# A change to a kernel

A Trainium2 kernel in raw Bass. Each change is traced through the code before it is run; then its result is given, and at the end why.

## The inputs

From the reference program:

~~~python
D_MODEL = 1024
BATCH = 1
SEQ = 256
DEPTH = 2
N_EVEN = (DEPTH + 1) // 2
N_ODD = DEPTH // 2
N_SUB = 3
RMS_EPS = 1e-6
FFN_RES = 0.5
D_FF = ((8 * D_MODEL // 3 + 127) // 128) * 128
POOL_WINDOWS = (2, 4, 8, 16)
POOL_GROUPS = len(POOL_WINDOWS)
POOL_DIM = D_MODEL // 2
POOL_GROUP_DIM = POOL_DIM // POOL_GROUPS
D_SSM = D_MODEL
SSD_HEADDIM = 64
SSD_HEADS = D_SSM // SSD_HEADDIM
SSD_GROUPS = 2
D_STATE = 128
CONV_K = 4
CONV_DIM = D_SSM + 2 * SSD_GROUPS * D_STATE
SSD_CHUNK = 128
IN_AB = POOL_DIM + D_SSM + CONV_DIM + SSD_HEADS
OUT_AB = POOL_DIM + D_SSM
MLA_HEADS = 16
QK_NOPE = 64
QK_ROPE = 32
V_DIM = 64
Q_LORA = 768
KV_LORA = 256
IN_MLA = Q_LORA + KV_LORA + QK_ROPE
ROPE_THETA = 10000.0
Q_BLOCK = 128
DEPTH_2 = 1
MEM_LEN = 256
HEAD_DIM = 64
N_HEADS = D_MODEL // HEAD_DIM
N_KV_GROUPS = 4
HEADS_PER_GROUP = N_HEADS // N_KV_GROUPS
CMP_BLOCK = 32
CMP_STRIDE = 16
SEL_BLOCK = 64
SEL_TOP_N = 16
WINDOW = 512
SEL_Q_CHUNK = 16
CONV_CH = D_MODEL
CONV_WIDTH = 31
def setup_inputs(seed=0):
    out = dict(first_inputs(seed))
    for name, value in second_inputs(seed + 1).items():
        if name != "x":
            out[name + "_2"] = value
    return out
def setup_inputs(seed=0):
    import zlib
    import numpy as np
    out = dict(_drawn_inputs(seed))
    spreads = {}
    factors = {'pool_scale': 6.117,
     'ssd_conv_b': 7.591,
     'ssd_d': 8.0,
     'ssd_norm_g': 4.305,
     'mla_q_norm_g': 8.0,
     'mla_kv_norm_g': 8.0,
     'norm_mix_g_2': 6.385,
     'conv_dw_b_2': 11.392,
     'conv_ln_g_2': 23.351,
     'conv_ln_b_2': 21.917,
     'cmp_pos_2': 3.568,
     'norm_x_g_2': 168.146,
     'norm_ffn_g_2': 11.502,
     'final_norm_g_2': 22.836}
    for name, (base, spread) in spreads.items():
        noise = np.random.default_rng([zlib.crc32(name.encode()), seed]).standard_normal(out[name].shape)
        drawn = base * np.exp(spread * noise) if base else spread * noise
        out[name] = __import__('jax').numpy.asarray(drawn.astype(out[name].dtype))
    for name, factor in factors.items():
        out[name] = (out[name] * factor).astype(out[name].dtype)
    return out
~~~

## The kernel

This version passes the check below. Parts that the changes do not touch are left out, as marked.

~~~python
from contextlib import ExitStack
import math
import numpy as np
import concourse.bass as bass
from concourse import mybir
F32 = mybir.dt.float32
F32R = mybir.dt.float32r
I32 = mybir.dt.int32
ALU = mybir.AluOpType
ACT = mybir.ActivationFunctionType
AX = mybir.AxisListType.X
P = 128
D = 1024
L = 256
QT = L // P
KT = D // P
FF = 2816
FT = FF // P
FG = FT // 2
EPS = 1e-6
NEG = -1e30
BLK = 1024
RING = 6
MODC = 512
N_MOD = 2 * 9 * D // MODC
HEADS = 16
# ... lines 27 to 41 left out
SML, NSML = offsets(SMALL)
# ... lines 43 to 45 left out
def build(nc, a):
    n_stream = N_BLOCKS
    ctx = ExitStack()
    with ctx:
        def sb(name, shape, dt=F32):
            return ctx.enter_context(nc.sbuf_tensor(name, shape, dt))
        def sem(name):
            return ctx.enter_context(nc.semaphore(name))
        class Count:
            def __init__(self, name):
                self.sem, self.n = sem(name), 0
            def up(self, by=1):
                self.n += by
                return by
# ... lines 60 to 66 left out
        act_s = sb("act_s", [P, 2, 512])
        g_hi = sb("g_hi", [P, 2, L], F32R)
        g_lo = sb("g_lo", [P, 2, L], F32R)
        cols = sb("cols", [P, NCOL])
        small = sb("small", [P, NSML])
        cst = sb("cst", [P, NCST])
        modc = sb("modc", [P, 144])
        sg = sb("sg", [P, 8])
        grow = sb("grow", [P, D])
        cb = sb("cb", [P, KT, 32])
        biasc = sb("biasc", [P, QT, 16, HEADS])
# ... lines 78 to 84 stand in the diff
        def col(name, i=0, n=1):
            return cols[:, COL[name][0] + i:COL[name][0] + i + n]
        def cs(name, lo=0, hi=None, rows=P):
            s, e = CST[name]
            return cst[0:rows, s + lo:(e if hi is None else s + hi)]
        def sm(name, lo=0, hi=None, rows=slice(0, P)):
            s, e = SML[name]
            return small[rows, s + lo:(e if hi is None else s + hi)]
        def ar(at, *shape, parts=slice(0, P)):
            n = int(np.prod(shape))
            assert at + n <= AW, (at, shape)
            v = arena[parts, at:at + n]
# ... lines 97 to 99 left out
                return v.rearrange("p (a b c) -> p a b c", b=shape[1], c=shape[2])
            return v
        ident = cs("ident")
# ... lines 103 to 109 stand in the diff
        diag_made, row_summed, row_kept = sem("gate_diagonal_made"), sem("gate_row_summed"), sem("gate_row_kept")
# ... lines 111 to 116 stand in the diff
        def split_hi(act, h):
            s = h % RING
            act.wait_ge(landed[s], 16 * (h // RING + 1))
            if h >= RING:
                act.wait_ge(used, h - (RING - 1))
            E.activation(w_hi[:, s, :], raw[:, s, :], ACT.Copy).then_inc(hi_done, 1)
        def split_lo(dve, h):
            s = h % RING
# ... lines 125 to 128 left out
        def next_split():
# ... lines 130 to 134 left out
            def _(act):
                split_hi(act, h)
            @block.vector
            def _(dve):
                split_lo(dve, h)
            for work in meanwhile:
                work()
        owed = [0]
        def pay_splits():
            while owed[0]:
                owed[0] -= 1
                next_split()
# ... lines 147 to 152 stand in the diff
                    sp.wait_ge(lo_done, i * RING + (s - RING + 1))
                    sp.dma_start(raw[:, s, :], a["stream"][bass.ds(i * RING + s, 1), :, :]
                                 .rearrange("a p n -> p (a n)")).then_inc(landed[s], 16)
            for h in range(n_stream // RING * RING, n_stream):
                sp.wait_ge(lo_done, h - RING + 1)
                sp.dma_start(raw[:, h % RING, :], a["stream"][h, :, :]).then_inc(landed[h % RING], 16)
        oh = ar(0, 512, parts=slice(0, 33))
        ohd = ar(512, 512, parts=slice(0, 32))
        relx = ar(1024, 16, parts=slice(0, 33))
        @block.gpsimd
        def _(pool):
# ... lines 164 to 191 stand in the diff
            dve.wait_ge(mod_used, c * 2 + 2)
            if not first:
                dve.wait_ge(mod_cols, c)
            VE.tensor_copy(modp, ps[6][:, :]).then_inc(mod_kept, 1)
        def mod_turn(pe, c, first=False):
            pe.wait_ge(mod_kept, c + 1)
            if not first:
                pe.wait_ge(mod_added, c)
            for j in range(4):
                last = TE.matmul(ps[7][:, j:j + 1], modp[:, j * P:(j + 1) * P], cs("sel"), start=True, stop=True)
            last.then_inc(mod_cols, 1)
        def mod_add(dve, c):
            dve.wait_ge(mod_cols, c + 1)
            sl = slice(c * 4, c * 4 + 4) if isinstance(c, int) else bass.ds(c * 4, 4)
            bl = slice(COL["mod_b"][0] + c * 4, COL["mod_b"][0] + c * 4 + 4) if isinstance(c, int) \
                else bass.ds(c * 4 + COL["mod_b"][0], 4)
# ... lines 208 to 215 stand in the diff
        def _(dve):
            dve.wait_ge(A.sem, A.n)
            VE.tensor_copy(cb[:, :, :], st[:, 0:8].unsqueeze(2).to_broadcast([P, KT, 32])).then_inc(V.sem, V.up())
        def bias_tables():
            @block.tensor
            def _(pe):
                pe.wait_ge(V.sem, V.n)
                pe.wait_ge(G.sem, G.n)
                pe.wait_ge(inputs.sem, inputs.n)
                TE.matmul(ps[0][0:16, :], relx, oh, start=True, stop=True).then_inc(T.sem, T.up())
                for q in range(QT):
# ... lines 227 to 263 stand in the diff
                    dve.wait_ge(first_in.sem, first_in.n)
                mod_keep(dve, c, first=c == 0)
            @block.tensor
            def _(pe):
                mod_turn(pe, c, first=c == 0)
# ... lines 269 to 307 stand in the diff
                @block.scalar
                def _(act):
                    act.wait_ge(V.sem, V.n)
                    act.wait_ge(A.sem, A.n)
                    for q in range(QT):
                        for s, (b, e) in enumerate(segs):
                            E.activation(dst(q)[:, b:e], src(q)[:, b:e], ACT.Square,
                                           accum_out=st[:, q * n + s:q * n + s + 1]).then_inc(A.sem, A.up())
                @block.vector
                def _(dve):
                    dve.wait_ge(A.sem, A.n)
                    for q in range(QT):
                        for s, (b, e) in enumerate(segs):
                            i = q * n + s
                            VE.tensor_scalar(st[:, 8 + i:9 + i], st[:, i:i + 1], 1.0 / (e - b), EPS,
                                               ALU.mult, ALU.add).then_inc(V.sem, V.up())
                @block.gpsimd
                def _(pool):
                    pool.wait_ge(V.sem, V.n)
                    GE.tensor_tensor(st[:, 16:16 + 2 * n], st[:, 8:8 + 2 * n],
                                       st[:, 60:61].to_broadcast([P, 2 * n]), ALU.pow).then_inc(G.sem, G.up())
                @block.vector
                def _(dve):
                    dve.wait_ge(G.sem, G.n)
                    for q in range(QT):
                        for s, (b, e) in enumerate(segs):
                            i = q * n + s
                            VE.tensor_scalar(dst(q)[:, b:e], src(q)[:, b:e], st[:, 16 + i:17 + i], None, ALU.mult).then_inc(V.sem, V.up())
                        for f in range(2):
                            src_ready[q, f] = V.n
                src = dst
            def pair_slot(kt):
                return (tmp if kt < 4 else act_s)[:, (kt // 2) % 2, :]
            entry = (V.n, A.n)
# ... lines 342 to 345 left out
            def transpose_tile(kt):
                @block.tensor
# ... lines 348 to 353 stand in the diff
                    if kt >= 4 and prior % 2 == 1:
                        pe.wait_ge(A.sem, emptied[prior])
                    for q in range(QT):
                        pe.wait_ge(V.sem, src_ready[q, kt // 4])
                        last = TE.transpose(bank_of(kt)[:, q * P:(q + 1) * P], src(q)[:, kt * P:(kt + 1) * P], ident)
                    last.then_inc(T.sem, T.up())
                turned_at[kt] = T.n
            def empty_tile(kt):
                bank, slot = bank_of(kt)[:, 0:L], pair_slot(kt)[:, (kt % 2) * L:(kt % 2 + 1) * L]
                if kt % 2 == 0:
                    @block.vector
# ... lines 365 to 370 stand in the diff
                            VE.tensor_scalar(slot, bank, scale(kt), None, ALU.mult).then_inc(V.sem, V.up())
                        else:
                            VE.tensor_scalar(slot, bank, scale(kt), shift(kt), ALU.mult, ALU.add).then_inc(V.sem, V.up())
                    emptied[kt] = V.n
                else:
                    @block.scalar
                    def _(act):
                        act.wait_ge(T.sem, turned_at[kt])
                        act.wait_ge(V.sem, entry[0])
                        if scale is None:
                            E.activation(slot, bank, ACT.Copy).then_inc(A.sem, A.up())
                        elif shift is None:
                            E.activation(slot, bank, ACT.Copy, scale=scale(kt)).then_inc(A.sem, A.up())
                        else:
                            E.activation(slot, bank, ACT.Identity, scale=scale(kt), bias=shift(kt)).then_inc(A.sem, A.up())
# ... lines 386 to 390 left out
                def _(act):
                    act.wait_ge(V.sem, emptied[kt])
                    act.wait_ge(A.sem, emptied[kt + 1])
                    E.activation(hi2, src2, ACT.Copy).then_inc(A.sem, A.up())
# ... lines 395 to 400 left out
                def _(dve):
                    dve.wait_ge(A.sem, hi_step[kt])
                    VE.tensor_tensor(lo2, src2, hi2.bitcast(F32), ALU.subtract).then_inc(V.sem, V.up())
# ... lines 404 to 417 left out
            def _(act):
                act.wait_ge(V.sem, V.n)
                act.wait_ge(T.sem, T.n)
                act.wait_ge(used, blocks["pe"])
                E.activation(t_hi[:, kt:kt + n, :].rearrange("p a b -> p (a b)"), src, ACT.Copy).then_inc(A.sem, A.up())
            @block.vector
            def _(dve):
                dve.wait_ge(A.sem, A.n)
                VE.tensor_tensor(t_lo[:, kt:kt + n, :].rearrange("p a b -> p (a b)"), src,
                                   t_hi[:, kt:kt + n, :].rearrange("p a b -> p (a b)").bitcast(F32), ALU.subtract).then_inc(V.sem, V.up())
# ... lines 428 to 459 left out
        def rows_product(n_kt, width, kt0=0, kind=None, put_off=False, chained=False):
# ... lines 461 to 507 left out
                    def _(pe):
                        gate_products(pe)
                    @block.scalar
                    def _(act):
                        gate_keep(act, kind)
# ... lines 513 to 536 left out
            def _(act):
                act.wait_ge(T.sem, T.n)
                act.wait_ge(used, blocks["pe"])
                act.wait_ge(V.sem, V.n)
                E.activation(tmp[0:n, 0, 0:L], bank[0:n, 0:L], ACT.Copy).then_inc(A.sem, A.up())
# ... lines 542 to 556 left out
            def _(pe):
                pe.wait_ge(A.sem, A.n)
                for q in range(QT):
                    last = TE.transpose(bank[:, q * n:(q + 1) * n], tmp[0:n, 0, q * P:(q + 1) * P], ident[0:n, 0:n])
                last.then_inc(T.sem, T.up())
# ... lines 562 to 593 left out
        def mod_first(c):
# ... lines 595 to 601 left out
        def ffn(call, n_mod, mod0, residual):
# ... lines 603 to 609 left out
            def pe_body(pe, i, first, last_body, mod):
# ... lines 611 to 631 left out
                if last_body:
                    for q in range(QT):
                        qs = slice(q * P, (q + 1) * P)
                        for t in range(2):
# ... lines 636 to 639 left out
                            for f in range(2):
                                fs = slice(f * 512, (f + 1) * 512)
# ... lines 642 to 651 left out
                for t in range(2):
# ... lines 653 to 655 left out
                    for q in range(QT):
                        qs = slice(q * P, (q + 1) * P)
                        for f in range(2):
                            fs = slice(f * 512, (f + 1) * 512)
# ... lines 660 to 687 left out
            def act_body(act, i, static, mod, more):
# ... lines 689 to 722 left out
            def emit(lo, hi, mod_of):
                loop = hi - lo > 1
                @block.tensor
                def _(pe):
# ... lines 727 to 729 left out
                    if loop:
                        with pe.Fori(lo, hi) as i:
                            pe_body(pe, i, False, False, mod_of(i))
                    else:
                        pe_body(pe, lo, lo == 0, lo == FG - 1, mod_of(lo))
                @block.scalar
                def _(act):
                    if loop:
                        with act.Fori(lo, hi) as i:
                            act_body(act, i, False, mod_of(i), True)
                    else:
                        m = mod_of(lo)
                        act_body(act, lo, True, m, m is not None and lo + 1 < n_mod)
                @block.vector
                def _(dve):
                    if loop:
                        with dve.Fori(lo, hi) as i:
                            dve_body(dve, i, False, mod_of(i))
                    else:
                        dve_body(dve, lo, True, mod_of(lo))
# ... lines 750 to 753 left out
            if n_mod:
                blocks["hi"] = h0 + RING
# ... lines 756 to 779 left out
        def add_residual(kind):
            for q in range(QT):
                @block.vector
                def _(dve):
# ... lines 784 to 790 left out
                    if kind is not None:
# ... lines 792 to 795 left out
                    for f in range(2):
                        fs = slice(f * 512, (f + 1) * 512)
                        if kind is not None:
                            dve.wait_ge(V.sem, V.n - 1)
                            VE.tensor_tensor(x[:, q, fs], x[:, q, fs], product[:, f, :], ALU.add).then_inc(V.sem, V.up())
# ... lines 801 to 808 stand in the diff
                def _(dve):
                    dve.wait_ge(T.sem, T.n)
                    dve.wait_ge(used, blocks["pe"])
                    dve.wait_ge(A.sem, A.n)
                    dve.wait_ge(mod_added, (max(sh, sc) + 8) // 4)
# ... lines 814 to 826 stand in the diff
        xc = ar(3108, 12, L)
        up = ar(6180, 4, 272)
        zt = ar(7268, QT, D)
        xdt, xde = ar(0, QT, D), ar(2048, D)
# ... lines 831 to 835 left out
        flat = {id(v): ar(s0 + 32 * k, 32) for k, v in enumerate((dtr, dtm, dte, dtu, dtv, adt, acs, eacs))}
# ... lines 837 to 841 left out
        def _(pool):
            pool.wait_ge(T.sem, T.n)
            pool.wait_ge(used, blocks["pe"])
            GE.memset(xb[:, :, 0:3], 0.0).then_inc(G.sem, G.up())
            GE.memset(up[:, :, 0:16], 0.0).then_inc(G.sem, G.up())
        def step_sizes():
            narrow_turn(16, ps[7])
            @block.vector
            def _(dve):
                dve.wait_ge(T.sem, T.n)
                dve.wait_ge(used, blocks["pe"])
                for q in range(QT):
                    VE.tensor_tensor(dtr[:, q, :], ps[7][:, q * 16:(q + 1) * 16], rowv[:, 0:16], ALU.add).then_inc(V.sem, V.up())
# ... lines 855 to 860 left out
            def _(act):
                act.wait_ge(V.sem, V.n)
                E.activation(dte, dtu, ACT.Exp).then_inc(A.sem, A.up())
                E.activation(alog, rowv[:, 16:32], ACT.Exp).then_inc(A.sem, A.up())
            @block.vector
            def _(dve):
                dve.wait_ge(A.sem, A.n)
                VE.tensor_scalar(dtu, dte, 1.0, None, ALU.add).then_inc(V.sem, V.up())
            @block.scalar
            def _(act):
                act.wait_ge(V.sem, V.n)
                E.activation(dtv, dtu, ACT.Ln).then_inc(A.sem, A.up())
# ... lines 873 to 887 left out
        def evac_xbc(pair, bank):
            dst = xb[:, 2 * pair:2 * pair + 2, 3:259] if pair < 6 else up[:, 2 * pair - 12:2 * pair - 10, 16:272]
            @block.scalar
            def _(act):
                act.wait_ge(T.sem, T.n)
                act.wait_ge(used, blocks["pe"])
                act.wait_ge(V.sem, V.n)
                E.activation(dst, bank[:, :].rearrange("p (a b) -> p a b", b=L), ACT.Copy).then_inc(A.sem, A.up())
# ... lines 896 to 898 left out
            def _(dve):
                dve.wait_ge(A.sem, A.n)
                dve.wait_ge(G.sem, G.n)
                for k in range(4):
                    for tl in (2 * pair, 2 * pair + 1):
# ... lines 904 to 906 left out
                        else:
                            VE.scalar_tensor_tensor(out=xc[:, tl, :], in0=xb[:, tl, k:k + L],
                                                      scalar=col("conv_w", 12 * k + tl), in1=xc[:, tl, :],
                                                      op0=ALU.mult, op1=ALU.add).then_inc(V.sem, V.up())
# ... lines 911 to 913 left out
            def _(act):
                act.wait_ge(V.sem, V.n)
                E.activation(xc[:, 2 * pair:2 * pair + 2, :], xc[:, 2 * pair:2 * pair + 2, :], ACT.Silu).then_inc(A.sem, A.up())
# ... lines 917 to 923 left out
        def window_step():
# ... lines 925 to 927 left out
            def _(dve):
                if step == 0:
                    dve.wait_ge(A.sem, A.n)
                    dve.wait_ge(G.sem, G.n)
                if step < 7:
                    dve.wait_ge(V.sem, V.n)
                for g, win in enumerate(windows):
# ... lines 935 to 937 left out
                    if step < 4 and w_ < win:
                        cur = up[:, g, :] if step == 0 else win_buf[g][1 - step % 2]
                        VE.tensor_tensor(win_buf[g][step % 2][:, 2 * w_:272], cur[:, 2 * w_:272],
                                           cur[:, w_:272 - w_], ALU.add).then_inc(V.sem, V.up())
                    elif step == 4:
                        VE.tensor_scalar(out[:, 16:272], total[:, 16:272], 1.0 / win, None, ALU.mult).then_inc(V.sem, V.up())
                    elif step == 5:
# ... lines 945 to 950 stand in the diff
        while win_at[0] < 7:
            window_step()
# ... lines 953 to 957 left out
        def _(pe):
            pe.wait_ge(V.sem, V.n)
            for c in range(QT):
# ... lines 961 to 966 stand in the diff
        @block.vector
        def _(dve):
# ... lines 969 to 974 left out
            for g in range(4):
                VE.tensor_scalar(tmp[:, g // 2, (g % 2) * L:(g % 2 + 1) * L],
                                   ps[4 + g // 2][:, (g % 2) * L:(g % 2 + 1) * L], col("pool_scale", g), None, ALU.mult).then_inc(V.sem, V.up())
# ... lines 978 to 996 left out
                def _(act):
                    act.wait_ge(V.sem, V.n)
                    E.activation(dend, dend, ACT.Exp).then_inc(A.sem, A.up())
                    E.activation(eacs, acs, ACT.Exp).then_inc(A.sem, A.up())
            if n % 2 == 0 and n < 4:
                @block.vector
                def _(dve):
                    dve.wait_ge(T.sem, T.n)
                    dve.wait_ge(used, blocks["pe"])
                    VE.tensor_copy(xs[:, q, t0 * P:(t0 + 4) * P], bank[:, :]).then_inc(V.sem, V.up())
# ... lines 1007 to 1070 left out
            def _(act):
                act.wait_ge(V.sem, less_at[n])
                E.activation(decay[:, n % 2, :], decay[:, n % 2, :], ACT.Exp).then_inc(A.sem, A.up())
# ... lines 1074 to 1076 left out
        for n in range(-1, 8):
# ... lines 1078 to 1083 left out
                def _(pe):
                    for g_ in range(2):
                        last = TE.matmul(ps[4 + g_][:, :], xc[:, 10 + g_, P:2 * P], state[:, g_ * 512:(g_ + 1) * 512],
                                         start=True, stop=True)
                    last.then_inc(T.sem, T.up())
# ... lines 1089 to 1108 left out
            def _(dve):
# ... lines 1110 to 1121 left out
                if n in (4, 5):
                    dve.wait_ge(V.sem, gone_at[n])
                    VE.tensor_tensor(ys[:, 1, gs], ys[:, 1, gs], act_s[:, n % 2, :], ALU.add).then_inc(V.sem, V.up())
                    dve.wait_ge(T.sem, y_at[3])
                    VE.tensor_tensor(ys[:, 0, gs], ys[:, 0, gs], ps[n % 2][:, :], ALU.add).then_inc(V.sem, V.up())
# ... lines 1127 to 1131 left out
        def _(dve):
            dve.wait_ge(V.sem, V.n)
            for g in range(2):
                dve.wait_ge(T.sem, y_at[5 + 2 * g])
                VE.tensor_tensor(ys[:, 1, g * 512:(g + 1) * 512], ys[:, 1, g * 512:(g + 1) * 512], ps[2 + g][:, :],
                                   ALU.add).then_inc(V.sem, V.up())
            for g in range(2):
                dve.wait_ge(V.sem, V.n - 1)
                VE.tensor_tensor(ys[:, 1, g * 512:(g + 1) * 512], ys[:, 1, g * 512:(g + 1) * 512],
                                   zt[:, 1, g * 512:(g + 1) * 512], ALU.mult).then_inc(V.sem, V.up())
        turn(lambda q: ys[:, q, :], KT, [(0, 512), (512, 1024)], lambda k: col("ssd_norm", k), None,
             dst=lambda q: xs[:, q, :])
        rows_product(12, D, kind=(mod_at(0, 5), 1.0), put_off=True)
        add_residual((mod_at(0, 5), 1.0))
        mod_first(PRE + FG)
        norm_x(lambda k, n: col("norm_g", 16 + k, n), (mod_at(0, 6), mod_at(0, 7)))
        ffn(1, FG, PRE + FG, (mod_at(0, 8), 0.5))
        mod_first(PRE + 2 * FG)
        norm_x(lambda k, n: col("norm_g", 24 + k, n), (mod_at(1, 0), mod_at(1, 1)))
        ffn(2, N_MOD - PRE - 2 * FG, PRE + 2 * FG, (mod_at(1, 2), 0.5))
        def attention(n, spans, dk, scores, values, dv, out, scale, bias, prepare=None, v0=0):
            at = [0]
            for kts in spans:
                at.append(at[-1] + P * len(kts))
            width = at[-1]
            prep_done, prep_free, exp_done, sc_free, pt_done, pt_evac, out_done = {}, {}, {}, {}, {}, {}, {}
            s_used, pv_done = {}, {}
            start = (V.n, A.n)
            for step in range(n + 3):
                h = step
                if prepare is not None and h < n:
                    prepare(h, prep_done, prep_free, start)
                h = step - 1
                if 0 <= h < n:
# ... lines 1166 to 1180 left out
                    def _(dve):
                        dve.wait_ge(T.sem, prep_free[h])
                        if bias is None:
                            VE.tensor_scalar(sl, bank[:, 0:width], scale, None, ALU.mult).then_inc(V.sem, V.up())
# ... lines 1185 to 1214 left out
                    def _(act):
                        act.wait_ge(T.sem, s_used[h])
                        E.activation(tmp[:, h % 2, 0:width], pbank[:, 0:width], ACT.Copy).then_inc(A.sem, A.up())
                        pt_evac[h] = A.n
# ... lines 1219 to 1253 left out
        def _(dve):
# ... lines 1255 to 1257 left out
            TWO_PI = 2 * math.pi
            parts, rest = [], TWO_PI
# ... lines 1260 to 1284 left out
        def _(act):
            act.wait_ge(V.sem, V.n)
            E.activation(sinr, ang, ACT.Sin).then_inc(A.sem, A.up())
            E.activation(cosr, rnd, ACT.Sin).then_inc(A.sem, A.up())
# ... lines 1289 to 1301 left out
        rows_product(KT, D, put_off=True)
# ... lines 1303 to 1322 left out
        rows_product(6, D, put_off=True)
# ... lines 1324 to 1332 left out
        def _(dve):
            dve.wait_ge(A.sem, A.n)
            for q in range(QT):
                q3 = qm[:, q, :].rearrange("p (h d) -> p h d", d=96)
                rope(dve, None, q3[:, :, 64:96], q, HEADS, q3[:, :, 64:80], q3[:, :, 80:96])
        for part in range(2):
            rows_product(2, D, kt0=6, chained=True, put_off=True)
            def keep_kv(q):
                for f in range(2):
                    src = ps[2 * q + f][:, :].rearrange("p (h d) -> p h d", d=P)
# ... lines 1343 to 1378 left out
        rows_product(KT, D, kind=(mod_at(1, 5), 1.0), put_off=True)
# ... lines 1380 to 1382 left out
        def norm_rows(gain):
            @block.gpsimd
            def _(pool):
                pool.wait_ge(V.sem, V.n)
                pool.dma_start(grow[:, :], a[gain][0:1, :].to_broadcast([P, D])).then_inc(later.sem, later.up(16))
            for q in range(QT):
                @block.scalar
                def _(act):
# ... lines 1391 to 1393 left out
                    for f in range(2):
                        fs = slice(f * 512, (f + 1) * 512)
                        act.wait_ge(V.sem, x_ready[q, f])
                        E.activation(ar(XN, QT, D)[:, q, fs], x[:, q, fs], ACT.Square, scale=1.0 / 32,
                                       accum_out=st[:, 2 * q + f:2 * q + f + 1]).then_inc(A.sem, A.up())
# ... lines 1399 to 1406 left out
                def _(dve):
                    dve.wait_ge(G.sem, G.n)
                    dve.wait_ge(later.sem, later.n)
                    for f in range(2):
                        fs = slice(f * 512, (f + 1) * 512)
# ... lines 1412 to 1450 left out
            def _(act):
                act.wait_ge(T.sem, T.n)
                act.wait_ge(used, blocks["pe"])
                act.wait_ge(V.sem, cin_step.get(pair - 2, cin_at))
                E.activation(s, bank[:, L:2 * L], ACT.Sigmoid).then_inc(A.sem, A.up())
            @block.vector
            def _(dve):
                dve.wait_ge(A.sem, A.n)
                VE.tensor_tensor(cin[:, pair, 30:286], bank[:, 0:L], s, ALU.mult).then_inc(V.sem, V.up())
# ... lines 1460 to 1463 left out
                def _(act):
                    act.wait_ge(T.sem, T.n)
                    act.wait_ge(used, blocks["pe"])
                    E.activation(gates[:, :, :].rearrange("p a b -> p (a b)"), ps[7][:, 0:96], ACT.Sigmoid).then_inc(A.sem, A.up())
# ... lines 1468 to 1486 left out
        def _(pool):
            pool.wait_ge(V.sem, V.n)
            pool.wait_ge(A.sem, A.n)
            GE.memset(act_s[:, :, :], 0.0).then_inc(G.sem, G.up())
        def evac_cmp_in(pair, bank):
            b3 = bank[:, :].rearrange("p (a b) -> p a b", b=L)
            dst = cmp_in[pair]
            @block.scalar
            def _(act):
                act.wait_ge(T.sem, T.n)
                act.wait_ge(used, blocks["pe"])
                for half in range(2):
                    src = b3[64 * half:64 * half + 64]
# ... lines 1500 to 1516 left out
                def _(act):
                    act.wait_ge(T.sem, T.n)
                    act.wait_ge(used, blocks["pe"])
                    E.activation(dst[:, 2 * pair:2 * pair + 2, :].rearrange("p a b -> p (a b)"), bank[:, :],
                                   ACT.Copy).then_inc(A.sem, A.up())
# ... lines 1522 to 1526 left out
        for kind in range(2):
            src = cmp_in[kind]
# ... lines 1529 to 1589 left out
        for _i in range(5):
# ... lines 1591 to 1596 left out
        rows_product(KT, D, chained=True, put_off=True)
# ... lines 1598 to 1621 left out
        def _(act):
            act.wait_ge(V.sem, V.n)
            E.activation(square, cv, ACT.Square).then_inc(A.sem, A.up())
# ... lines 1625 to 1650 left out
        def _(act):
            act.wait_ge(V.sem, V.n)
            E.activation(pn, pn, ACT.Exp).then_inc(A.sem, A.up())
# ... lines 1654 to 1669 left out
            def _(dve):
                dve.wait_ge(T.sem, T.n)
                dve.wait_ge(used, blocks["pe"])
                VE.tensor_scalar(rstd, ps[7][:, 0:L], 1.0 / D, EPS, ALU.mult, ALU.add).then_inc(V.sem, V.up())
            @block.scalar
            def _(act):
                act.wait_ge(V.sem, V.n)
                E.activation(rstd, rstd, ACT.Sqrt).then_inc(A.sem, A.up())
            @block.vector
            def _(dve):
                dve.wait_ge(A.sem, A.n)
                VE.reciprocal(rstd, rstd).then_inc(V.sem, V.up())
                dve.wait_ge(V.sem, V.n)
                VE.tensor_tensor(cv, cv, rstd.unsqueeze(1).to_broadcast([P, KT, L]), ALU.mult).then_inc(V.sem, V.up())
            @block.scalar
            def _(act):
                act.wait_ge(V.sem, V.n)
                for k in range(KT):
                    E.activation(cv[:, k, :], cv[:, k, :], ACT.Silu, scale=col("ln_g", k), bias=col("ln_b", k)).then_inc(A.sem, A.up())
# ... lines 1689 to 1697 left out
            def _(act):
                act.wait_ge(T.sem, T.n)
                act.wait_ge(used, blocks["pe"])
                act.wait_ge(V.sem, V.n)
                E.activation(tmp[:, 1, :], ps[6][:, :], ACT.Copy).then_inc(A.sem, A.up())
# ... lines 1703 to 1725 left out
        rows_product(KT, D, chained=True)
# ... lines 1727 to 1742 left out
        def _(dve):
# ... lines 1744 to 1746 left out
            for q in range(QT):
                for f in range(2):
                    fs = slice(f * 512, (f + 1) * 512)
# ... lines 1750 to 1766 left out
        def _(dve):
            dve.wait_ge(biasld.sem, biasld.n)
# ... lines 1769 to 1788 left out
        rows_product(KT, D, put_off=True)
        kx, vx, qx, ox = ar(2048, KT, L), ar(4096, QT, D), ar(6144, KT, L), ar(8192, QT, D)
        @block.tensor
        def _(pe):
            pe.wait_ge(later.sem, later.n)
# ... lines 1794 to 1797 left out
        rows_product(KT, D, put_off=True)
# ... lines 1799 to 1811 left out
        rows_product(KT, D, put_off=True)
# ... lines 1813 to 1817 left out
        def _(sp):
            sp.wait_ge(V.sem, V.n)
            sp.dma_start(a["out"].rearrange("(q p) d -> p q d", p=P), x[:, :, :]).then_inc(stored.sem, stored.up(16))
            sp.wait_ge(stored.sem, stored.n)
# ... lines 1822 to 1841 left out
def pack_stream(i):
    ab, mi, w = i["ab_w_in"][0], i["mla_w_in"][0], i["w_in_2"][0]
    uq, ukv, xkv = i["mla_w_uq"][0], i["mla_w_ukv"][0], i["xkv_w_2"][0]
    parts = [
# ... lines 1846 to 1879 left out
def pack_small(i):
# ... lines 1881 to 1884 left out
    relb = np.concatenate([i["rel_bias_2"], np.zeros((96, 16), f)], axis=0)
# ... lines 1886 to 1937 left out
~~~

## The check

Each version is built for the chip and then run in the instruction-level simulator with its race detector on. The run must end, and the outputs must be finite and agree with the reference within bounds. A version can fail by a data race, a semaphore race, a deadlock, NaN or inf, wrong values, a read of memory that it has not written, or a refusal by the build. The simulator fills memory that was never written with NaN and refuses most reads of bytes that still belong to an earlier tile. The race detector takes semaphore waits and drains, with what follows from them, as order. Queue order serves between TensorE's matmuls and transposes, except in the row-tile case below; on another engine it does not order a compute instruction's write after an earlier compute instruction's read, whatever the distance. It also counts as data races, when nothing orders them, two engines on one PSUM bank and 32-partition quadrant, reads included; two matmuls from different row tiles of one tiling mode into one bank and quadrant; and two Pool instructions in which different Q7 cores both read or both write the same 16 partitions, the cores being counted from each operand's start partition. A wait on an engine's compute instruction covers its earlier compute instructions. Most reads of SBUF or PSUM bytes last written under another tensor's name are refused, padding included.

## Change 1, to the kernel above

~~~diff
--- before.py
+++ after.py
@@ -78,7 +78,8 @@
         st = sb("st", [P, 64])
         rowv = sb("rowv", [P, 48])
         posi = sb("posi", [P, QT], I32)
-        AW = 16448
+        u_keep = sb("u_keep", [16, 384])
+        AW = 16464
         arena = sb("arena", [P, AW])
         ps = [ctx.enter_context(nc.psum_tensor(f"ps{i}", [P, 512], F32)) for i in range(8)]
         u_dram = nc.dram_tensor("u_scratch", [HEADS, P, 384], F32, kind="Internal").ap()
@@ -103,7 +104,7 @@
         V, A, T, G = Count("vector_steps"), Count("scalar_steps"), Count("tensor_steps"), Count("pool_steps")
         landed = [sem(f"block_landed{i}") for i in range(RING)]
         hi_done, lo_done, used = sem("block_hi_done"), sem("block_lo_done"), sem("block_used")
-        mod_landed = [sem("mod_landed0"), sem("mod_landed1")]
+        mod_landed = [[sem(f"mod_landed{pair}{half}") for half in range(2)] for pair in range(3)]
         mod_used = sem("mod_half_used")
         gated, gate_hi, gate_lo = sem("hidden_gated"), sem("hidden_hi_done"), sem("hidden_lo_done")
         silu_done = sem("silu_done")
@@ -111,6 +112,7 @@
         mod_kept, mod_cols, mod_added = sem("mod_kept"), sem("mod_columns"), sem("mod_added")
         inputs, later, scratch, stored = Count("inputs_landed"), Count("rows_landed"), Count("scratch_stored"), Count("output_stored")
         biasld, first_in = Count("bias_landed"), Count("columns_and_constants_landed")
+        small_in = Count("small_weights_landed")
         block = ctx.enter_context(nc.Block())
         E, VE, TE, GE = nc.scalar, nc.vector, nc.tensor, nc.gpsimd
         blocks = {"pe": 0, "hi": 0, "lo": 0}
@@ -147,6 +149,8 @@
         @block.sync
         def _(sp):
             for s in range(RING):
+                if s == 2:
+                    sp.wait_ge(mod_landed[0][1], 32)
                 sp.dma_start(raw[:, s, :], a["stream"][s, :, :]).then_inc(landed[s], 16)
             with sp.Fori(1, n_stream // RING) as i:
                 for s in range(RING):
@@ -164,28 +168,41 @@
             for dst, src in ((cols[:, :], a["cols"]), (cst[:, :], a["const"])):
                 pool.dma_start(dst, src).then_inc(first_in.sem, first_in.up(16))
             for dst, src in ((x[:, :, :], a["x"].rearrange("(q p) d -> p q d", p=P)),
-                             (small[:, :], a["small"]), (rowv[:, :], a["rows"][0:1, :].to_broadcast([P, 48])),
+                             (rowv[:, :], a["rows"][0:1, :].to_broadcast([P, 48])),
                              (posi[:, :], a["positions"]), (oh, a["onehot"][:, 0:512]), (ohd, a["onehot"][0:32, 512:1024]),
                              (relx[0:32, :], a["small"][0:32, SML["relb"][0]:SML["relb"][1]])):
                 pool.dma_start(dst, src).then_inc(inputs.sem, inputs.up(16))
+            pool.dma_start(small[:, :], a["small"]).then_inc(small_in.sem, small_in.up(16))
             GE.memset(relx[32:33, :], NEG).then_inc(G.sem, G.up())
             pool.wait_ge(G.sem, G.n)
             GE.memset(st[:, 60:62], -0.5).then_inc(G.sem, G.up())
-        mraw = ar(2048, 2, 4, MODC)
-        modp = ar(6144, MODC)
-        def mod_load(act, half, c, first=False):
-            if not first:
+        PRE = 4
+        modp = ar(1616, MODC)
+        mraw = [[ar(2128 + (2 * pair + half) * 4 * MODC, 4, MODC) for half in range(2)] for pair in range(3)]
+        def mod_pair(c):
+            return c % 3 if isinstance(c, int) and c < PRE else 1
+        def mod_load(act, half, c, extra=0):
+            if isinstance(c, int) and c < 3:
+                pass
+            elif isinstance(c, int) and c <= PRE:
+                act.wait_ge(mod_used, max((c - 3) * 2 + half + 1, extra))
+            else:
                 act.wait_ge(mod_used, c * 2 + (half - 1))
-            act.dma_start(mraw[:, half, :, :], (a["mod_w"][c, half, :, :] if isinstance(c, int) else
+            pair = mod_pair(c)
+            act.dma_start(mraw[pair][half], (a["mod_w"][c, half, :, :] if isinstance(c, int) else
                           a["mod_w"][bass.ds(c, 1), half, :, :].rearrange("a p n -> p (a n)"))
-                          .rearrange("p (t n) -> p t n", t=4)).then_inc(mod_landed[half], 16)
+                          .rearrange("p (t n) -> p t n", t=4)).then_inc(mod_landed[pair][half], 16)
+        def mod_landings(c):
+            if isinstance(c, int) and c < PRE:
+                return 16 * (c // 3 + 1)
+            return c * 16 - 16 * (PRE - 2)
         def mod_products(pe, c, first=False):
             for half in range(2):
-                pe.wait_ge(mod_landed[half], c * 16 + 16)
+                pe.wait_ge(mod_landed[mod_pair(c)][half], mod_landings(c))
                 if half == 0 and not first:
                     pe.wait_ge(mod_kept, c)
                 for t in range(4):
-                    last = TE.matmul(ps[6][32 * t:32 * t + 32, :], cb[:, half * 4 + t, :], mraw[:, half, t, :],
+                    last = TE.matmul(ps[6][32 * t:32 * t + 32, :], cb[:, half * 4 + t, :], mraw[mod_pair(c)][half][:, t, :],
                                      start=(half == 0), stop=(half == 1), tile_position=(0, 32 * t))
                 last.then_inc(mod_used, 1)
         def mod_keep(dve, c, first=False):
@@ -208,8 +225,9 @@
             VE.tensor_tensor(modc[:, sl], ps[7][:, 0:4], cols[:, bl], ALU.add).then_inc(mod_added, 1)
         @block.scalar
         def _(act):
-            for half in range(2):
-                mod_load(act, half, 0, first=True)
+            for c in range(3):
+                for half in range(2):
+                    mod_load(act, half, c)
             act.wait_ge(first_in.sem, first_in.n)
             E.activation(st[:, 0:8], col("c", 0, 8), ACT.Silu).then_inc(A.sem, A.up())
         @block.vector
@@ -227,37 +245,55 @@
                     for n in range(N_CMP):
                         d0 = 256 + q * P - (16 * n + 31)
                         last = TE.matmul(ps[1][:, (q * 16 + n) * 16:(q * 16 + n + 1) * 16], ohd[:, d0:d0 + P],
-                                         sm("relb", rows=slice(0, 32)), start=True, stop=True)
+                                         relx[0:32, :], start=True, stop=True)
                 last.then_inc(T.sem, T.up())
             @block.vector
             def _(dve):
                 dve.wait_ge(T.sem, T.n)
                 dve.wait_ge(used, blocks["pe"])
-                VE.tensor_copy(ar(1100, 512, parts=slice(0, 16)), ps[0][0:16, :]).then_inc(V.sem, V.up())
+                VE.tensor_copy(u_keep[:, :], ps[0][0:16, 0:384]).then_inc(V.sem, V.up())
                 for q in range(QT):
                     VE.tensor_copy(biasc[:, q, 0:N_CMP, :],
                                      ps[1][:, q * 256:q * 256 + N_CMP * 16].rearrange("p (n h) -> p n h", h=16)).then_inc(V.sem, V.up())
-            @block.scalar
-            def _(act):
-                act.wait_ge(V.sem, V.n)
-                act.dma_start(u_dram, ar(1100, 384, parts=slice(0, 16)).unsqueeze(1)
-                                      .to_broadcast([HEADS, P, 384])).then_inc(scratch.sem, scratch.up(16))
-        PRE = 5
+        def normalize(src, dst, src_ready, landed_first=None):
+            pooled = {}
+            halves = (slice(0, 512), slice(512, 1024))
+            for q in range(QT):
+                @block.scalar
+                def _(act):
+                    act.wait_ge(A.sem, A.n)
+                    act.wait_ge(T.sem, T.n)
+                    act.wait_ge(used, blocks["pe"])
+                    if landed_first is not None:
+                        act.wait_ge(landed_first.sem, landed_first.n)
+                    for f, fs in enumerate(halves):
+                        act.wait_ge(V.sem, src_ready[q, f])
+                        E.activation(dst(q)[:, fs], src(q)[:, fs], ACT.Square, scale=1.0 / 32,
+                                       accum_out=st[:, 2 * q + f:2 * q + f + 1]).then_inc(A.sem, A.up())
+                @block.gpsimd
+                def _(pool):
+                    pool.wait_ge(A.sem, A.n)
+                    GE.tensor_scalar(st[:, 8 + q:9 + q], st[:, 2 * q:2 * q + 1], st[:, 2 * q + 1:2 * q + 2], EPS,
+                                       ALU.add, ALU.add).then_inc(G.sem, G.up())
+                    pool.wait_ge(G.sem, G.n)
+                    GE.tensor_tensor(st[:, 16 + q:17 + q], st[:, 8 + q:9 + q], st[:, 60:61], ALU.pow).then_inc(G.sem, G.up())
+                pooled[q] = G.n
+            @block.vector
+            def _(dve):
+                for q in range(QT):
+                    dve.wait_ge(G.sem, pooled[q])
+                    for f, fs in enumerate(halves):
+                        VE.tensor_scalar(dst(q)[:, fs], src(q)[:, fs], st[:, 16 + q:17 + q], None, ALU.mult).then_inc(V.sem, V.up())
+                        src_ready[q, f] = V.n
+        XN = AW - 2048
+        first_norm = {(q, f): V.n for q in range(QT) for f in range(2)}
         for c in range(PRE):
-            if c == 2:
-                for _i in range(RING):
-                    next_split()
-                bias_tables()
             @block.tensor
             def _(pe):
                 if c == 0:
                     pe.wait_ge(V.sem, V.n)
                     pe.wait_ge(first_in.sem, first_in.n)
                 mod_products(pe, c, first=c == 0)
-            @block.scalar
-            def _(act):
-                for half in range(2):
-                    mod_load(act, half, c + 1)
             @block.vector
             def _(dve):
                 if c == 0:
@@ -269,39 +305,28 @@
             @block.vector
             def _(dve):
                 mod_add(dve, c)
+            if c == 0:
+                @block.scalar
+                def _(act):
+                    for half in range(2):
+                        mod_load(act, half, 3)
+                bias_tables()
+            if c == 1:
+                normalize(lambda q: x[:, q, :], lambda q: ar(XN, QT, D)[:, q, :], first_norm, landed_first=inputs)
+                for _i in range(2):
+                    next_split()
+        @block.scalar
+        def _(act):
+            for half in range(2):
+                mod_load(act, half, PRE, extra=2 * PRE)
         x_ready = {}
         kt_ready = {}
         turned = {"at": (0, 0)}
-        def turn(src, n_kt, segs=None, scale=None, shift=None, kt0=0, dst=None, ready=None):
-            halves = (slice(0, 512), slice(512, 1024))
+        def turn(src, n_kt, segs=None, scale=None, shift=None, kt0=0, dst=None, ready=None, done=False):
             src_ready = ready or {(q, f): V.n for q in range(QT) for f in range(2)}
-            pooled = {}
             if segs and segs[0] == (0, D):
-                for q in range(QT):
-                    @block.scalar
-                    def _(act):
-                        act.wait_ge(A.sem, A.n)
-                        act.wait_ge(T.sem, T.n)
-                        act.wait_ge(used, blocks["pe"])
-                        for f, fs in enumerate(halves):
-                            act.wait_ge(V.sem, src_ready[q, f])
-                            E.activation(dst(q)[:, fs], src(q)[:, fs], ACT.Square, scale=1.0 / 32,
-                                           accum_out=st[:, 2 * q + f:2 * q + f + 1]).then_inc(A.sem, A.up())
-                    @block.gpsimd
-                    def _(pool):
-                        pool.wait_ge(A.sem, A.n)
-                        GE.tensor_scalar(st[:, 8 + q:9 + q], st[:, 2 * q:2 * q + 1], st[:, 2 * q + 1:2 * q + 2], EPS,
-                                           ALU.add, ALU.add).then_inc(G.sem, G.up())
-                        pool.wait_ge(G.sem, G.n)
-                        GE.tensor_tensor(st[:, 16 + q:17 + q], st[:, 8 + q:9 + q], st[:, 60:61], ALU.pow).then_inc(G.sem, G.up())
-                    pooled[q] = G.n
-                @block.vector
-                def _(dve):
-                    for q in range(QT):
-                        dve.wait_ge(G.sem, pooled[q])
-                        for f, fs in enumerate(halves):
-                            VE.tensor_scalar(dst(q)[:, fs], src(q)[:, fs], st[:, 16 + q:17 + q], None, ALU.mult).then_inc(V.sem, V.up())
-                            src_ready[q, f] = V.n
+                if not done:
+                    normalize(src, dst, src_ready)
                 src = dst
             elif segs:
                 n = len(segs)
@@ -348,6 +373,10 @@
                 def _(pe):
                     if kt == 0:
                         pe.wait_ge(A.sem, entry[1])
+                    if done and kt == 2:
+                        pe.wait_ge(mod_kept, PRE)
+                    if done and kt == 3:
+                        pe.wait_ge(mod_added, PRE)
                     prior = kt - 2
                     if kt >= 4 and prior % 2 == 0:
                         pe.wait_ge(V.sem, emptied[prior])
@@ -365,6 +394,8 @@
                     def _(dve):
                         dve.wait_ge(T.sem, turned_at[kt])
                         dve.wait_ge(A.sem, entry[1])
+                        if done and kt == 0:
+                            dve.wait_ge(V.sem, entry[0])
                         if scale is None:
                             VE.tensor_copy(slot, bank).then_inc(V.sem, V.up())
                         elif shift is None:
@@ -801,8 +832,7 @@
                         else:
                             VE.tensor_tensor(x[:, q, fs], x[:, q, fs], ps[2 * q + f][:, :], ALU.add).then_inc(V.sem, V.up())
                         x_ready[q, f] = V.n
-        XN = AW - 2048
-        def norm_x(gain, mods=None):
+        def norm_x(gain, mods=None, ready=None):
             if mods is not None:
                 sh, sc = mods
                 @block.vector
@@ -814,13 +844,14 @@
                     VE.scalar_tensor_tensor(out=sg[:, :], in0=modc[:, sc:sc + 8], scalar=1.0, in1=gain(0, 8),
                                               op0=ALU.add, op1=ALU.mult).then_inc(V.sem, V.up())
                 turn(lambda q: x[:, q, :], KT, [(0, D)], lambda k: sg[:, k:k + 1], lambda k: modc[:, sh + k:sh + k + 1],
-                     dst=lambda q: ar(XN, QT, D)[:, q, :], ready=dict(x_ready) or None)
+                     dst=lambda q: ar(XN, QT, D)[:, q, :], ready=ready or dict(x_ready), done=ready is not None)
             else:
                 turn(lambda q: x[:, q, :], KT, [(0, D)], lambda k: gain(k, 1), None,
-                     dst=lambda q: ar(XN, QT, D)[:, q, :], ready=dict(x_ready) or None)
+                     dst=lambda q: ar(XN, QT, D)[:, q, :], ready=dict(x_ready))
         def mod_at(layer, which):
             return layer * 72 + which * 8
-        norm_x(lambda k, n: col("norm_g", k, n), (mod_at(0, 0), mod_at(0, 1)))
+        owed[0] = RING - 2
+        norm_x(lambda k, n: col("norm_g", k, n), (mod_at(0, 0), mod_at(0, 1)), ready=first_norm)
         ffn(0, FG, PRE, (mod_at(0, 2), 0.5))
         norm_x(lambda k, n: col("norm_g", 8 + k, n), (mod_at(0, 3), mod_at(0, 4)))
         xb = ar(0, 12, 259)
@@ -945,6 +976,10 @@
                         VE.tensor_tensor(out[:, 16:32], total[:, 16:32], cs("recip", 16 * g, 16 * g + 16), ALU.mult).then_inc(V.sem, V.up())
                     elif step == 6:
                         VE.tensor_tensor(out[:, 16:272], out[:, 16:272], up[:, g, 16:272], ALU.subtract).then_inc(V.sem, V.up())
+        @block.scalar
+        def _(act):
+            act.dma_start(u_dram, u_keep[:, :].unsqueeze(1)
+                          .to_broadcast([HEADS, P, 384])).then_inc(scratch.sem, scratch.up(16))
         meanwhile.append(window_step)
         rows_product(KT, D, chained=True, put_off=True)
         meanwhile.clear()
@@ -961,6 +996,8 @@
                 TE.matmul(ps[7][:, c * 16:(c + 1) * 16], cs("upper"), adt[:, c, :], start=True, stop=True)
             TE.matmul(ps[7][:, 32:48], cs("ones"), adt[:, 0, :], start=True, stop=True).then_inc(T.sem, T.up())
             for g in range(4):
+                if g == 0:
+                    pe.wait_ge(small_in.sem, small_in.n)
                 TE.matmul(ps[4 + g // 2][:, (g % 2) * L:(g % 2 + 1) * L], sm("pool_w", g * P, (g + 1) * P),
                             win_buf[g][WIN_LAST[g]][:, 16:272], start=True, stop=True).then_inc(T.sem, T.up())
         pooled_at = T.n
~~~

### Trace

1. The diff, hunk by hunk.
- Adds `u_keep` [16, 384], and `AW` goes 16448 to 16464.
- `mod_landed` becomes three pairs by two halves; `small_in` is new.
- SP's prologue waits on `mod_landed[0][1]` at 32 before block 2.
- Pool loads: `small` moves to its own count.
- `PRE` 5 to 4; `modp` moves to 1616, `mraw` to 2128 with six buffers; `mod_load`, `mod_landings` and `mod_products` are indexed by pair.
- The startup loads three chunks; `bias_tables` reads `relx` and writes `u_keep`; its DMA moves to the window step.
- `normalize` is split out and run at c == 1; the splits are redistributed.
- `turn` gets `done`, with waits at kt 2 and 3.
- `norm_x` gets `ready`; `owed[0] = RING - 2`.
- `sm("pool_w")` gets a `small_in` wait.

2. Space. `u_keep` takes 1536 bytes per partition and the arena grows 64. The total cannot be formed, because lines 60 to 66 are left out. Growth is about 1.6 KB. Inside the arena: `modp` 1616..2128, `mraw` 2128 + 6*2048 = 14416. `XN` = 16464 - 2048 = 14416. The six buffers end exactly where XN begins. `ohd` is 512..1024, `relx` 1024..1040, `oh` 0..512; none reaches 1616.

3. Chunk counts. Chunks 0, 1, 2 go to pairs 0, 1, 2 and chunk 3 to pair 0. `mod_pair(4)`: 4 < PRE is false, so pair 1. Every later chunk uses pair 1. `mod_landings`: c=0,1,2 give 16, c=3 gives 32, c=4 gives 64 - 32 = 32, c=5 gives 48. Pair 1 lands chunk 1 (16), chunk 4 (32), chunk 5 (48). These agree.

4. Buffer reuse. Chunk 3 waits for `mod_used` at max(0+half+1, 0), so 1 and 2: chunk 0's halves, which used pair 0. Chunk 4 waits for max(2+half+1, 8) = 8, thus chunks 0 to 3 all read. A loop chunk c waits `c*2 + half - 1`: c=5 half 0 waits 9, which is chunk 4's first half; half 1 waits 10. Correct for a single pair.

5. Can a count be met by different increments? Each `mod_landed` semaphore has one DMA in flight: pair 0 chunk 3 is issued after chunk 0 was consumed, which needed 16. Pair 1 chunk 4 comes after chunk 1 was consumed. So no mixing. SP waits for `mod_landed[0][1]` >= 32, reached only when both of its DMAs have landed. Is any later DMA on that semaphore? None. Fine.

6. Deadlock by that SP wait? Chunk 3's load needs `mod_used` 2, which needs `cb`, which needs the Silu after `first_in`, then PE. ACT's queue: six loads, `first_in` wait, Silu, then at c == 0 chunk 3's load. PE's chunk 0 needs none of stream blocks 2 to 5. Before the c == 1 splits nothing needs a block. The splits `next_split` twice use blocks 0 and 1, issued before the wait. So it progresses.

7. `mod_products` for c=1 waits `mod_kept` 1, DVE's own queue: `mod_keep(0)` before. `bias_tables` at c == 0 sits after `mod_add(0)`. Its PE part waits V, G, `inputs`: V.n is `cb`'s copy, G.n covers the Pool memsets. Its ps[0], ps[1] are unused before. `relx[0:32, :]` is [32, 16] starting at partition 0, landed under `inputs`; `ohd[:, ...]` is 32 partitions. Both are legal matmul operands at K=32. The `relx` DMA comes from the same source columns as `sm("relb")`, so the values match.

8. `u_keep`: DVE writes [16, 384] from ps[0][0:16, 0:384]; the DMA reads it on ACT later. The old DMA waited `V.sem, V.n`; the new one states no wait in its block. Does ACT's queue hold an earlier wait? Yes: numerous ACT waits on V between, for example `act.wait_ge(V.sem, src_ready[q, f])` in `norm_x`, with V values above the copy's. `evac_xbc` also waits V.n. A wait by ACT on a later DVE increment covers earlier DVE instructions. Closed.

9. Readers of `u_dram`: the load waits on `scratch` in left-out lines (near `biasld`). Those use `scratch.n` at trace time, after this point, since the biases belong to a later attention. If that load were traced before the window step it would wait 0; its placement is not printed. `biasc` is read later through V. The load's `dve.wait_ge(biasld.sem...)` is at line 1768, near the end, while line 1590's loop is also far beyond, so a place after line 945 is plausible.

10. `first_norm` values: `V.n` at the definition, which is after `cb`'s copy only. In `normalize` at c == 1, ACT waits A.n, T.n (`bias_tables`), `used` at 0, `inputs`, then V. ACT writes XN half from x: arena 14416.., no one else there. `st[:, 0:4]` is the accumulator target. But `st[:, 0:8]` holds Silu(c), read by DVE's `cb` copy. That copy is V increment 1, and `first_norm` = V.n = 1, waited by ACT. Ordered. Is `V.n` counted at that moment including `cb`? The definition follows the `cb` block, so yes.

11. Pool: reads st[:, 0:2] after A.n, writes st[:, 8]; `st[:, 60:61]` was written by Pool's memset. Same-engine read of it: the memset's G increment is covered by `pool.wait_ge(G.sem, G.n)` between. For q=1, st[:, 9:10] and 17 are disjoint columns.

12. DVE multiplies: waits `pooled[q]`, writes dst over ACT's Squares. Pool waited for A, so DVE follows ACT transitively. It reads x, landed by `inputs`: ACT waited for that, and the chain reaches DVE. `src_ready` is `first_norm`, mutated in place. Then c=2, 3 use `mod_keep` and `mod_add`, unchanged.

13. Queue order on ACT: `normalize` and two splits come after chunk 3's load. ACT's chunk 4 load comes after the loop and waits `mod_used` 8. Splits need `landed`, blocks 0 and 1. DVE: the multiplies wait on Pool, which waits on ACT, which waits `T.n` and `inputs`. PE's c=2 waits on `mod_kept` 2, made by `mod_keep(1)` earlier in DVE's queue. No cycle.

14. `turn` with `done`: `entry = (V.n, A.n)` at entry. PE kt=0 waits A, each transpose waits `src_ready`. bank_of(kt) is not printed; the waits at kt 2 on `mod_kept` PRE and kt 3 on `mod_added` PRE suggest banks 4 to 7 or similar with kt=2 at ps[6] and kt=3 at ps[7]. `mod_kept` 4 means chunk 3's copy from ps[6] ended; `mod_added` 4 means chunk 3's read of ps[7] ended. Those are exactly the final values then.
Question: banks at kt 0 and 1, ps[4] and ps[5], are untouched before. Good.

15. Slots: `pair_slot` uses `tmp`, unused earlier. The DVE scale reads `sg` and `modc`. The block before `turn` waits `mod_added` (max(0, 8)+8)//4 = 4, chunks 0 to 3, columns 0 to 15. PRE = 4 is enough. The new DVE wait `entry[0]` covers its own `sg`. ACT on odd kt waits `entry[0]` too, covering `sg`; `modc` comes earlier on DVE. `modc` increments go to `mod_added`, and the `sg` instruction follows that wait.

16. Splits: two at startup plus `owed` 4 equals RING. `pay_splits` callers are left out. `ffn` sets `blocks["hi"] = h0 + RING` only if n_mod, so the bookkeeping must have been paid; with `owed` as the existing mechanism for `put_off`, normal callers pay in `turn`. `norm_x` first wait `used` 0 is harmless.

17. `ffn(0, FG, PRE, ...)`: chunks 4 to 14, then PRE + FG = 15 and so on; `mod_at(0,2)` needs columns 16 to 23, chunks 4 and 5. `mod_at(0,3..4)` reaches 40, chunk 9. N_MOD = 36; the third call takes 36 - 26 = 10 chunks, at most FG = 11. With `mod_at(1,2)` columns 88 to 95 at chunks 22, 23. `mod_at(1,0..1)` reaches 88, chunk 21, done by call 1 (15 to 25). Columns `mod_at(0,8)` 64..71 are chunks 16 and 17; all fit. `mod_first` loads and those in the ffn loops use bass expressions; `mod_landings(i)` gives i*16 - 32, legal affine forms as before.

18. Does pair 1, 6224..10320, or `modp` 1616..2128 collide with arena use in the ffn or between calls? Between: `mod_first(PRE + FG)` loads chunk 15, but the prefetch could already be in flight: `act_body` passes `more` = `lo + 1 < n_mod`, so the last body of a call stops. The products in ffn use the arena through `mraw`, `modp`, and XN before it. The hidden tensors are separate names. Mixer views end by add_residual; the following `norm_x` writes XN, above 10320. `mod_first` loads 6224.. while old readers such as `zt` 7268..9316 and the old range 2048..6144 both overlapped mixer data; lines 595 to 601 are not printed. Its issue after `add_residual` follows the readers if it waits as before: ACT waits there are unseen. `zt`'s last reader is DVE, before `turn`'s ACT Squares that wait V; so ordered on ACT. `xc` and `up` end earlier.

19. Arena write after the startup buffers: mixer's `xb` 0..3108 memsets by Pool wait T and `used`; `oh`, `modp` readers are PE, covered by T. `xc`, `up` at 3108..7268 hit `mraw` pair 0 to 2, read by PE mod matmuls, covered by later T waits. Under one name `arena`, bytes are written before reading.

20. `small`: only `sm("pool_w")` is shown reading, with PE waiting `small_in` before it. Other `sm` readers come later; PE ones are covered. NaN from old `relb` use is gone.

21. Forecast: no fault is found in the printed lines. The riskiest new access is the waitless `u_dram` store reading `u_keep`; ACT's earlier V waits close it. Unprinted `bank_of`, `mod_first` and budget remain.

Verdict before the run: it passes the check (chance of passing: 77 in 100).

### Result

The version deadlocked.

~~~text
DeadlockException: Deadlock detected!
simulate(): machine quiescent with 12 timeline(s) still parked — deadlock:
  Core 0: DVE waits for an instruction of its own.
  The program has branches, so an instruction said to be still to come may never run.
  Core 0: DVE is stuck at I-3593 (TensorScalarPtr, kernel.py:844): mod_added (Sem129) is 15 and must be >= 16. DVE I-4000 (TensorTensor, kernel.py:225) would add 1, but comes 42 instructions after this wait, on the same engine; 5 more instructions would add to it.
  Core 0: SP is stuck at I-16915 (FusedRegOps, just before kernel.py:158): block_lo_done (Sem111) is 107 and must be >= 108. DVE I-3769 (TensorTensor, kernel.py:128) would add 1, but comes 27 instructions after I-3593, where DVE is stuck; 204 more instructions would add to it.
  Core 0: ACT is stuck at I-3653 (EventSemaphore, just before kernel.py:416): tensor_steps (Sem102) is 58 and must be >= 60. PE I-3638 (Matmult, kernel.py:387) would add 1, but comes 1 instruction after I-3636, where PE is stuck; 
~~~

## Trying a fix

DVE is stuck with `mod_added` at 15, needing 16. `norm_x` waits `(max(sh, sc) + 8) // 4`; for `mod_at(0, 6)` and `mod_at(0, 7)` that is (56 + 8) // 4 = 16. `PRE = 4` and the `FG` = 11 chunks of `ffn(0, ...)` finish only 15. Chunk 15 now belongs to `ffn(1, ...)`, traced after this norm, so the missing add comes later in DVE's own queue. The SP entry waits behind DVE; the ACT entry waits on PE, whose cause is cut off. `PRE = 4` set it off. A repair must finish chunk 15 before that norm. A fifth startup chunk does so without new use of `ps[6]` and `ps[7]` after the mixer. It needs its own load, and pair 1 then lands chunks 1, 4, 5, so chunk 5 needs 48.

~~~diff
--- before.py
+++ after.py
@@ -177,5 +177,5 @@
             pool.wait_ge(G.sem, G.n)
             GE.memset(st[:, 60:62], -0.5).then_inc(G.sem, G.up())
-        PRE = 4
+        PRE = 5
         modp = ar(1616, MODC)
         mraw = [[ar(2128 + (2 * pair + half) * 4 * MODC, 4, MODC) for half in range(2)] for pair in range(3)]
@@ -196,5 +196,5 @@
             if isinstance(c, int) and c < PRE:
                 return 16 * (c // 3 + 1)
-            return c * 16 - 16 * (PRE - 2)
+            return c * 16 - 16 * (PRE - 3)
         def mod_products(pe, c, first=False):
             for half in range(2):
@@ -306,9 +306,10 @@
             def _(dve):
                 mod_add(dve, c)
-            if c == 0:
+            if c < 2:
                 @block.scalar
                 def _(act):
                     for half in range(2):
-                        mod_load(act, half, 3)
+                        mod_load(act, half, c + 3)
+            if c == 0:
                 bias_tables()
             if c == 1:
~~~

Five startup chunks and eleven make 16, as the norm asks; the later norms of layer 1 find 27 and 36. Chunk 4 waits `mod_used` 3 and 4, chunk 1's reads of pair 1; chunk 5 waits 10, all five chunks. Landings on pair 1 become 16, 32, 48, then 16 per chunk. No space is added. The attentions after the deadlock were never reached, so a hidden fault there, in arena reuse or the bias load, is the main risk. Chance of passing: 77 in 100.

The patched version passed the check.

The pass confirms that the sixteenth chunk cures the deadlock, and the run ends with right values, though the patched version was not run on a chip. The added load of chunk 4 waits only for the reads that it must follow, at 3 and 4; the first half of chunk 5 waits for 10 where 9 would do. That the first `ffn` call adds eleven chunks rests on left-out lines, but the 15 in the message agrees with it. The patch gives up the start of four chunks; the three hunks were tested only together. The forecast's "later norms of layer 1" with 36 chunks guesses at a left-out call: the one printed is `(mod_at(1, 0), mod_at(1, 1))`, which finds 27.

## Why change 1 failed

The rule shows in `norm_x`: where only DVE raises a count, as with `mod_added`, a wait by DVE must be met by the increments that stand before it in DVE's queue, since DVE cannot reach its own later `mod_add`. With `PRE = 5`, the start and the first `ffn` call together gave exactly the count needed, with none to spare.

A chip would hang too: the Trainium skill on debugging hangs names unsatisfiable semaphore waits as a cause (not run).

The trace in hindsight. Step 17 went wrong. It tested `mod_at(0,2)`, `mod_at(0,3..4)`, `mod_at(0,8)`, `mod_at(1,0..1)` and `mod_at(1,2)` and concluded "all fit", but skipped `mod_at(0, 6)` and `mod_at(0, 7)`, the very `norm_x` placed just before the second `ffn` call. It had itself put chunk 15 in call 1 ("done by call 1 (15 to 25)").

Step 15 evaluated the same wait formula for the first `norm_x` only. Evaluating it for the four printed `norm_x` calls with modulation gives 4, 10, 16 and 22, against 4, 15, 15 and 26 chunks added by then; the third falls one short. In the patched version the chunks added by then are 5, 16, 16 and 27.

Step 13's "No cycle" holds only for the startup queues it followed and was never extended past the first `ffn`. Step 20's "NaN from old `relb` use is gone" names a fault that the passing kernel did not have. Step 19's "hit `mraw` pair 0 to 2" is also wrong, though harmless: `xc` and `up` end at 7268 and pair 2 starts at 10320, so only pairs 0 and 1 are hit. Step 17's claim that the `mod_first` loads use bass expressions does not match the calls either, which pass the plain integers `PRE + FG` and `PRE + 2 * FG`.

To carry over. When a change moves a shared schedule constant such as `PRE`, evaluate every wait that counts the scheduled work, at each call site, against the increments that can happen before that wait is passed; on the waiting engine itself these are only the ones that stand before it.
